# A change to a kernel

A Trainium2 kernel in raw Bass. Each change is traced through the code before it is run; then its result is given, and at the end why.

## The inputs

From the reference program:

~~~python
D_MODEL = 1024
BATCH = 1
SEQ = 256
DEPTH = 2
CTX_LEN = 256
GRID_W = 64
EPS = 1e-6
ADA_CHUNKS = 9
D_FF = 2816
FFN_RESIDUAL_WEIGHT = 0.5
D_MIX = D_MODEL
MLA_HEADS = 8
NOPE_DIM = 64
ROPE_DIM = 32
AXIS_DIM = ROPE_DIM // 2
QK_HEAD_DIM = NOPE_DIM + ROPE_DIM
V_HEAD_DIM = 64
Q_LORA = 384
KV_LORA = 256
ATT_WIDTH = MLA_HEADS * V_HEAD_DIM
ROPE_BASE = 10000.0
Q_BLOCK = 128
SG_GROUPS = 4
SG_GROUP_DIM = 64
SG_WIDTH = SG_GROUPS * SG_GROUP_DIM
CHUNK = 128
CONV_WIDTH = 256
CONV_K = 3
OFF_KV = Q_LORA
OFF_KPE = OFF_KV + KV_LORA
OFF_SG = OFF_KPE + ROPE_DIM
OFF_CONV = OFF_SG + 2 * SG_WIDTH
MIX_IN_DIM = OFF_CONV + 3 * CONV_WIDTH
HEAD_DIM = 64
D_MIX_2 = D_MODEL
D_MLSTM = D_MIX_2 // 2
D_NA = D_MIX_2 - D_MLSTM
H_MLSTM = D_MLSTM // HEAD_DIM
H_NA = D_NA // HEAD_DIM
N_GATE = 4 * H_MLSTM
D_IN = 4 * D_MLSTM + 3 * D_NA + N_GATE
MLSTM_CHUNK = 64
NA_ROWS_MAX = 8
NA_COLS = 16
D_FF_2 = 4 * D_MODEL
N_MOD = 6
F_BIAS_LO = 3.0
F_BIAS_HI = 6.0
_drawn_inputs = setup_inputs
def setup_inputs(seed=0):
    out = dict(first_inputs(seed))
    for name, value in second_inputs(seed + 1).items():
        if name != "x":
            out[name + "_2"] = value
    return out
def setup_inputs(seed=0):
    import zlib
    import numpy as np
    out = dict(_drawn_inputs(seed))
    spreads = {}
    factors = {'g_ffn1': 8.0,
     'g_mix': 5.236,
     'g_q_lat': 8.0,
     'g_kv_lat': 6.754,
     'g_q_head': 8.0,
     'g_k_head': 8.0,
     'g_sgu': 55.233,
     'b_spatial': 50.897,
     'g_out': 5.562,
     'g_ffn2': 8.0,
     'norm1_g_2': 6.916,
     'mlstm_norm_g_2': 64.0,
     'rpb_2': 50.088,
     'norm2_g_2': 4.84,
     'final_g_2': 8.116}
    for name, (base, spread) in spreads.items():
        noise = np.random.default_rng([zlib.crc32(name.encode()), seed]).standard_normal(out[name].shape)
        drawn = base * np.exp(spread * noise) if base else spread * noise
        out[name] = jnp.asarray(drawn.astype(out[name].dtype))
    for name, factor in factors.items():
        out[name] = (out[name] * factor).astype(out[name].dtype)
    return out
~~~

## The kernel

This version passes the check below. Parts that the changes do not touch are left out, as marked.

~~~python
from collections import namedtuple
from contextlib import ExitStack
import numpy as np
import concourse.bass as bass
from concourse import mybir
P = 128
D = 1024
DC = D // P
LAT, CTX = 256, 256
TOK = LAT + CTX
HALVES = ((0, LAT, 0), (LAT, TOK, 1))
EPS = 1e-6
GRID_W = 64
D_FF = 2816
PAIRS = D_FF // P
Q_LORA, KV_LORA, ROPE = 384, 256, 32
NOPE, QK, VD = 64, 96, 64
HEADS = 8
SG = 256
CONV = 256
QC, KC = Q_LORA // P, KV_LORA // P
ADA = (9, 9, 6, 6)
ADA_AT = tuple(sum(ADA[:l]) for l in range(4))
D_MLP = 4 * D
MC = D_MLP // P
# ... lines 26 to 32 left out
ATTN_BANK = 1
MIX_BANKS = (3, 2)
GATING_BANKS = (4, 5)
# ... lines 36 to 41 stand in the diff
               {"P1": 1, "P2": 2, "P3": 3, "P7": 6, "P5": 4, "P6": 7, "P4": 5})
FREE_WITH = {"P2": 1, "P3": 5, "P7": 2, "P5": 4, "P6": 6, "P4": 7}
FED_BANK = 7
IDLE_BANK = 3
FED_BESIDE = {("ffn1", 0): (5, 2), ("ffn2", 0): (5, 2), ("ffn1", 1): (5, 2), ("ffn2", 1): (4, 0), ("mlp", 2): (1, 2)}
FED_RING = 4
U_SWIGLU, U_DOWN = 2 * PAIRS, PAIRS
MIX_FM = QC + KC + 1 + 6 + 2
FM_BEFORE = QC + KC + 1
AT_GATE, AT_SGU, AT_KEYS, AT_QUERIES, AT_CV = FM_BEFORE, (FM_BEFORE + 2, FM_BEFORE + 4), FM_BEFORE + 3, FM_BEFORE + 5, FM_BEFORE + 8
CV_ORDER = ((1, 0), (2, 0), (1, 1), (2, 1), (0, 0), (0, 1))
CV_BEFORE, CV_HEADS = 1, 5
CV_BESIDE = len(CV_ORDER) - CV_BEFORE
AT_VALUES = AT_CV + CV_BEFORE
U_MIX = AT_VALUES + 1
UPS = tuple([("key", c) for c in range(4)] + [("rope", r) for r in range(2)] + [("nope", c) for c in range(4)])
# ... lines 58 to 74 left out
    at, off = {}, 0
    def put(key, width):
        nonlocal off
        at[key] = (off, width)
# ... lines 79 to 97 left out
    CONSTS[_name] = (_off, _w)
    _off += _w
N_CONSTS = _off
# ... lines 101 to 107 stand in the diff
class NormSpec:
    pass
def make_plan():
    count = dict.fromkeys(COUNTED, 0)
# ... lines 112 to 115 left out
    def phase(kind, **more):
        adds = more.pop("adds")
        ph = Phase(kind=kind, at=Counts(**count), **more)
# ... lines 119 to 122 left out
    def norm(what, chunks, tokens, pieces, shifted, layer):
        n = chunks * pieces
        wide = ({"norm2": "mlp"}.get(what, what), layer) in SEVEN
        ada = plan[-1].ada if plan[-1].kind == "down7" else 0
        return phase("norm", what=what, chunks=chunks, tokens=tokens, pieces=pieces, shifted=shifted, layer=layer,
                     ada=ada, adds=dict(ada=ada, fed=ada, sq=chunks, sum=1, std=1, rstd=1, scaled=4 if wide else n, nout=n if shifted else 0))
    def swiglu(layer, which, tokens):
        ada, beside_down = FED_BESIDE.get((which, layer), (0, 0))
        halves = tokens // LAT
        norm(which, DC, tokens, halves, True, layer)
        if (which, layer) in SEVEN:
            phase("up7", layer=layer, which=which, tokens=tokens, ada=ada, n=PAIRS,
# ... lines 135 to 141 stand in the diff
        phase("down", layer=layer, which=which, tokens=tokens, n=U_DOWN, src="hidden", glu_end=count["glu"],
              adds=dict(unit=U_DOWN, out=4 * U_DOWN, h=DC * halves))
    phase("ada", blocks=2, adds=dict(unit=2 * DC, ada=2))
    for l in range(2):
        tokens = TOK if l == 0 else LAT
        halves = tokens // LAT
# ... lines 148 to 150 left out
        phase("mix_in", layer=l, tokens=tokens, tiles=tiles,
              adds=dict(unit=U_MIX, acc=MIX_FM + tiles, evac=MIX_FM + tiles, up=len(UPS)))
# ... lines 153 to 158 left out
        phase("heads", layer=l, tokens=tokens, tiles=tiles,
              adds=dict(unit=CV_BESIDE, head=HEADS, headtile=HEADS * tiles))
# ... lines 161 to 163 left out
    for l in range(2, 4):
        tokens = TOK if l == 2 else LAT
        halves, tiles = tokens // LAT, tokens // P
        norm("norm1", DC, TOK, 2, True, l)
        phase("gates", layer=l, adds=dict(unit=1 + 2 * 4, gates=1))
        phase("pairs", layer=l, tokens=tokens, tiles=tiles, adds=dict(pair=HP, pairtile=2 * HP * tiles))
        phase("mix2", layer=l, which="mix2", tokens=tokens, n=U_OUT, adds=dict(unit=U_OUT, out=4, h=DC * halves))
        norm("norm2", DC, tokens, halves, True, l)
        if ("mlp", l) in SEVEN:
            ada, beside_down = FED_BESIDE["mlp", l]
# ... lines 174 to 180 stand in the diff
              adds=dict(unit=MC, out=4 * MC, h=DC * halves))
    norm("final", DC, LAT, 1, False, 4)
    return plan, count
PLAN, TOTAL = make_plan()
FED_MLP = next(ph.at.ada - 1 for ph in PLAN if ph.kind == "up7" and ph.which == "mlp")
FED = [ph.at.ada - 1 + b for ph in PLAN if ph.kind in ("up7", "swiglu", "norm") for b in range(ph.ada)]
def build(nc, stream, fed_w, pair_m, pair_n, na_bias, sg_w, masks, consts, params, xT, ctxT, ctx2T, outT):
    units = TOTAL["unit"]
    with ExitStack() as ctx:
        def sb(name, shape):
            return ctx.enter_context(nc.sbuf_tensor(name, shape, F32))
        def sem(name):
            return ctx.enter_context(nc.semaphore(name))
# ... lines 194 to 202 left out
        gate = sb("gate", [P, 16])
# ... lines 204 to 213 left out
        def carve(*shape):
            n = int(np.prod(shape))
            part = mix[:, mix_at[0]:mix_at[0] + n]
# ... lines 217 to 249 left out
        PS = ctx.enter_context(nc.psum_tensor("PS", [P, 8, 512], F32))
# ... lines 251 to 256 left out
        sq = arena[:, 24:32, :]
# ... lines 258 to 299 left out
        weights_used = sem("weights_used")
# ... lines 301 to 310 left out
        ada_done = sem("ada_done")
# ... lines 312 to 318 left out
        h_ready = sem("h_ready")
        norm_sq = sem("norm_sq")
# ... lines 321 to 326 left out
        dve_chain = sem("dve_chain")
# ... lines 328 to 359 left out
        seven_prep = sem("seven_prep")
        seven_comb = sem("seven_comb")
        seven_made = sem("seven_made")
# ... lines 363 to 368 stand in the diff
        pairn_in = sem("pairn_in")
        bias_in = sem("bias_in")
        gate_mm = sem("gate_mm")
# ... lines 372 to 448 left out
        def squares(ph):
            if ph.what == "norm1" and ph.layer == 3:
                return mix[:, 1280:5376].rearrange("p (c n) -> p c n", n=TOK)
            at = {"q_lat": 25, "kv_lat": 28, "sg": 21, "cv": 23, "attn": 0}.get(ph.what, 24)
            return arena[:, at:at + ph.chunks, :]
        def norm_bank(ph):
            before = [q for q in PLAN[:PLAN.index(ph)] if q.kind in ("down", "down7", "mix1", "mix2")]
# ... lines 456 to 460 left out
        def fed_block(ph, j):
            block, part = divmod(j - (3 if ph.kind == "swiglu" else 2), 4)
            return block if part == 3 and 0 <= block < ph.ada else None
        def fed_places(block):
            return (fed_sums2, fed_ring2) if FED[block] >= FED_MLP else (fed_sums, fed_ring)
        def made_at(ph, j, event):
# ... lines 467 to 472 stand in the diff
            else:
                bank, half = 3 * b + PLACE[product][0], PLACE[product][1]
            return PS[:, bank, half * HALF:(half + 1) * HALF]
        def hidden_halves(c):
            return hidden[:, c, 0:HALF], hidden[:, c, HALF:TOK]
        def sums_of(ph, j):
            if ph.kind == "down7":
                return [t[:, j % 2, half * HALF:(half + 1) * HALF] for t in (fold1, fold2) for half in range(2)]
            if ph.which == "mlp":
                return [*hidden_halves(2 * j), *hidden_halves(2 * j + 1)]
            return [sa[:, j % 2, 0:HALF], sa[:, j % 2, HALF:TOK], *hidden_halves(j)]
# ... lines 484 to 501 left out
        def h_wait(eng, ph, c):
            if ph.at.h == 0:
# ... lines 504 to 510 stand in the diff
            return [q for q in PLAN[:PLAN.index(ph)] if q.kind in ("down", "down7", "mix1", "mix2")][-1]
        gate_sums = nc.dram_tensor("gate_sums", (64, TOK), F32, kind="Internal").ap()
        block = ctx.enter_context(nc.Block())
        @block.sync
        def _(sp):
# ... lines 516 to 520 left out
            with sp.Fori(1, whole) as i:
                for s in range(RING):
                    sp.wait_ge(weights_used, i * RING + (s - RING + 2))
                    sp.dma_start(ring[:, s, :], stream[bass.ds(i * RING + s, 1)].rearrange("o p n -> p (o n)"))\
                        .then_inc(weights_in[s], 16)
            for u in range(whole * RING, units):
                sp.wait_ge(weights_used, u - RING + 2)
# ... lines 528 to 596 left out
        def _(pe):
# ... lines 598 to 601 left out
            def ada_units(ph, block, j, k, i=0, rounds=1):
# ... lines 603 to 605 left out
                for kk in range(2):
                    s = unit_in(ph.at.unit, j + kk, i, rounds)
                    for half in range(2):
# ... lines 609 to 611 left out
                        if half == 0:
                            m.then_inc(weights_used, 1)
                if k == DC - 2:
                    m.then_inc(ada_mm, 1)
            def fed_sum(ph, block, bank, free):
                pe.wait_ge(ada_done, free)
                pe.wait_ge(fed_used, DC * (ph.at.fed + block + 1))
# ... lines 619 to 623 left out
            def fed_turn(ph, block, bank, row, free):
                pe.wait_ge(ada_done, free)
# ... lines 626 to 633 left out
            def ada_turn(ph, block, i=0):
                banks = ADA_BANKS
                pe.wait_ge(ada_done, i + (ph.at.ada + block))
# ... lines 637 to 649 left out
            def norm(ph):
                s = norm_spec(ph)
                if ph == PLAN[1]:
                    return
                if ph.what == "attn":
# ... lines 655 to 661 stand in the diff
                    fed_sum(ph, 0, 5, ph.at.ada)
                else:
                    busy(IDLE_BANK, (512, 256))
                for n, q in enumerate(in_a_row(ph)):
# ... lines 666 to 670 left out
                    busy(IDLE_BANK, (512, 512))
            def busy(bank, columns):
                for n in columns:
# ... lines 674 to 685 stand in the diff
                spread(rstd[:, place, :], norm_spec(ph).bank, ph.tokens).then_inc(norm_spread, 1)
            def spread(src, bank, tokens):
                rows = tokens // 4
# ... lines 689 to 698 left out
            def fm_unit(s, bank, tokens, first=None, counted=True):
                for k in range(DC):
# ... lines 701 to 704 left out
                    if k == 0 and counted:
                        m.then_inc(weights_used, 1)
# ... lines 707 to 722 left out
            def up7(ph):
                last = PLAN[PLAN.index(ph) - 1]
                def product(j, name, made=None):
                    b, at = j % 2, unit_at(ph, j)
                    if name == "P1":
                        unit_in(ph.at.unit, at)
                        if j >= 2:
                            pe.wait_ge(seven_folded, ph.at.fold + j - 1)
                    if name == "P3":
                        pe.wait_ge(seven_prep, ph.at.prep + j + 1)
                        if j == 0:
                            pe.wait_ge(norm_out, last.at.nout + 2 * DC)
                    if name == "P4" and j:
                        pe.wait_ge(seven_folded, ph.at.fold + j)
                    if name in ("P7", "P5", "P6", "P4") and j < 2:
                        pe.wait_ge(seven_comb, ph.at.comb + ("P7", "P5", "P6", "P4").index(name) + 1)
                    s0, s1 = (ph.at.unit + at) % RING, (ph.at.unit + at + 1) % RING
                    out = region(b, name)
                    for k in range(4):
                        if j == 0 and name in ("P1", "P2"):
                            pe.wait_ge(norm_out, last.at.nout + k + 1 + 4 * (name == "P2"))
                        part = slice(k * P, (k + 1) * P)
                        upper = slice(512 + k * P, 512 + (k + 1) * P)
                        weights, moving = {
                            "P1": (ring[:, s0, part], xn[:, k, 0:HALF]),
                            "P2": (ring[:, s0, upper], xn[:, 4 + k, 0:HALF]),
                            "P3": (pair_s4[:, b, part], xn[:, 4 + k, HALF:TOK]),
                            "P7": (ring[:, s1, part], comb3[:, k, :]),
                            "P5": (pair_s1[:, b, part], xn[:, k, HALF:TOK]),
                            "P6": (pair_s2[:, b, part], comb2[:, k, :]),
                            "P4": (ring[:, s1, upper], comb4[:, k, :])}[name]
                        m = pe.matmul(out, weights, moving, start=k == 0, stop=k == 3)
                        if k == 0 and (name in ("P1", "P3") if j > 1 else
                                       (j, name) in ((0, "P1"), (0, "P3"), (1, "P5"), (1, "P4"))):
                            m.then_inc(weights_used, 1)
                    if name in ("P2", "P6", "P4"):
                        m.then_inc(seven_made, 1)
# ... lines 760 to 767 left out
                pe.wait_ge(ada_done, last.at.ada + last.ada)
                for j in range(2):
                    for name in ("P5", "P6", "P4"):
                        product(j, name)
                for j in range(2, ph.n):
# ... lines 773 to 775 left out
                    for name in PRODUCTS:
                        product(j, name)
                        if name == "P7" and block is not None:
# ... lines 779 to 785 stand in the diff
                    s1, s2, s4, t1, t2, t3, t4 = step_tiles(t)
                    b11, b12 = hidden_halves(2 * i)
                    b21, b22 = hidden_halves(2 * i + 1)
                    part = slice(np_ * P, (np_ + 1) * P)
# ... lines 790 to 819 stand in the diff
                                 start=k == 0, stop=True, skip_group_check=True)
            def mix2(ph):
                pe.wait_ge(pair_done, ph.at.pair + CREDIT)
# ... lines 823 to 825 left out
                for k in LATE_ROWS:
                    for m_ in range(DC):
                        m = mix2_row(ph, k, m_)
                        if k == 3:
                            if m_ in (0, 2, 4):
                                m.then_inc(weights_used, 1)
                        elif m_ % 2:
                            m.then_inc(out_ready, 1)
                        else:
                            m.then_inc(weights_used, 1)
            def down(ph):
                src = hidden
                head = ph.n % RING or RING
                def rows(i, k):
                    s = unit_in(ph.at.unit, k, i)
                    pe.wait_ge(glu_done, i * RING + (ph.glu_end - ph.n + k + 1))
                    for m_ in range(DC):
                        if isinstance(i, int) and k == 0 and m_ == 1:
                            pe.wait_ge(ada_done, ph.at.ada)
# ... lines 845 to 850 left out
                        if m_ == 0:
                            m.then_inc(weights_used, 1)
# ... lines 853 to 860 left out
            def mix_in(ph):
                q, kv, val, gat, sgn, cvn, hd = beside(ph)
                made = [0]
# ... lines 864 to 869 left out
                def gate_tile(t):
                    bank = bank_of(made[0])
                    s = [unit_in(ph.at.unit, AT_GATE + e) for e in range(2)]
                    for k in range(DC):
# ... lines 874 to 876 left out
                        if (t, k) in ((0, 0), (ph.tiles - 1, 4)):
                            m.then_inc(weights_used, 1)
# ... lines 879 to 882 left out
                pe.wait_ge(ada_done, q.at.ada)
# ... lines 884 to 891 left out
                unit = lambda j: unit_in(ph.at.unit, j)
                U = ph.at.up
                def up(n):
                    kind, c = UPS[n]
                    part = slice(c * P, (c + 1) * P)
                    if n >= 2:
                        pe.wait_ge(up_copied, U + n - 1)
                    if kind == "key":
                        weights = [ring[:, unit(AT_KEYS), k * 512:(k + 1) * 512] for k in range(KC)]
                    elif kind == "nope":
                        weights = [ring[:, unit(AT_QUERIES), k * 512:(k + 1) * 512] for k in range(2)]
                        weights.append(ring[:, unit(AT_QUERIES + 1), 0:512])
                    else:
                        weights = [ring[:, unit(AT_QUERIES + 1), 512 + k * 256:768 + k * 256] for k in range(2)]
                        weights.append(ring[:, unit(AT_QUERIES + 2), 0:256])
                    source, cols = (kvlat, TOK) if kind == "key" else (qlat, ph.tokens)
                    for k, w in enumerate(weights):
                        m = pe.matmul(PS[:, n % 2, 0:cols], w[:, part], source[:, k, 0:cols],
                                      start=k == 0, stop=k == len(weights) - 1)
                        if k == 0 and n in (0, 4):
                            m.then_inc(weights_used, 1)
# ... lines 913 to 1160 left out
            def gates(ph):
# ... lines 1162 to 1171 left out
                def product(mixer, name):
                    u0 = ph.at.unit + 1 + 4 * mixer
                    for u in {"P1": (0,), "P2": (1,), "P7": (2,), "P4": (3,)}.get(name, ()):
                        unit_in(u0, u)
                    a11, a12, s3, a22 = (ring[:, (u0 + u) % RING, :] for u in range(4))
                    s1, s2, s4 = value_s[mixer]
                    tokens, weights = {"P1": (xn[:, 0:4, 0:HALF], a11), "P2": (xn[:, 4:8, 0:HALF], a12),
                                       "P3": (xn[:, 4:8, HALF:TOK], s4), "P7": (comb3, s3), "P5": (value_t1, s1),
                                       "P6": (comb2, s2), "P4": (comb4, a22)}[name]
                    if name == "P3":
                        pe.wait_ge(v_prep, 2 * G + mixer + 1)
                    if name in ("P7", "P5", "P6", "P4") and mixer == 0:
                        pe.wait_ge(v_comb, 4 * G + ("P7", "P5", "P6", "P4").index(name) + 1)
                    if mixer:
                        if name == "P1":
                            pe.wait_ge(v_copied, 2 * G + 1)
                        else:
                            pe.wait_ge(v_summed, 14 * G + FREE_WITH[name])
                    for t in range(2):
                        for k in range(4):
                            m = pe.matmul(PS[:, VALUE_BANKS[mixer][name], t * 256:(t + 1) * 256],
                                          tokens[:, k, t * P:(t + 1) * P], weights[:, k * 256:(k + 1) * 256],
                                          start=k == 0, stop=k == 3)
                            if (mixer, name, k, t) == (0, "P1", 0, 0) or (mixer, name, t) == (1, "P1", 0) or \
                                    (mixer, name, t) == (1, "P4", 0) and k < 3:
                                m.then_inc(weights_used, 1)
                    m.then_inc(v_made, 1)
# ... lines 1199 to 1243 left out
            def pairs(ph):
# ... lines 1245 to 1303 left out
                def iteration(i, last):
                    step = DC // per
# ... lines 1306 to 1320 left out
                    def beside(spot):
# ... lines 1322 to 1324 left out
                        for k, m_ in rows[len(rows) * spot // spots:len(rows) * (spot + 1) // spots]:
                            m = mix2_row(after, k, m_)
                            if (k, m_) == rows[0]:
                                m.then_inc(weights_used, 1)
# ... lines 1329 to 1352 left out
            def mlp(ph):
# ... lines 1354 to 1369 left out
        def _(act):
            chain = [0]
            def link(ins):
                chain[0] += 1
                ins.then_inc(act_chain, 1)
                act.wait_ge(act_chain, chain[0])
# ... lines 1376 to 1381 left out
            def ada_copy(ph, block, i=0, bank=ADA_BANKS[0], row=0):
                act.wait_ge(ada_mm, i + (ph.at.ada + block))
                act.activation(adarow2[:, row, :], PS[:, bank, :], ACT.Copy).then_inc(ada_row, 1)
# ... lines 1385 to 1391 left out
            def square(ph, c):
                act.activation(squares(ph)[:, c, 0:ph.tokens], norm_spec(ph).src[:, c, 0:ph.tokens], ACT.Square)\
                    .then_inc(norm_sq, 1)
# ... lines 1395 to 1401 left out
                               scale=1.0 / s.dim).then_inc(norm_std, 1)
            def stats(ph):
                s = norm_spec(ph)
# ... lines 1405 to 1411 stand in the diff
                std_of(ph)
            def norm(ph):
                s = norm_spec(ph)
                if ph.what == "attn":
# ... lines 1416 to 1421 left out
                if before_seven(ph):
                    for a, b, cnd in s.pieces:
                        for c in range(ph.chunks):
                            if cnd == 0:
                                norm_copy(ph, c)
                            act.wait_ge(norm_scaled, ph.at.scaled + 2 * cnd + c // 4 + 1)
                            act.activation(s.dst[:, c, a:b], s.dst[:, c, a:b], ACT.Identity, bias=s.shift(c, cnd),
                                           scale=s.gain(c, cnd)).then_inc(norm_out, 1)
                elif ph.shifted:
                    n = 0
                    for c in range(ph.chunks):
                        norm_copy(ph, c)
                        for a, b, cnd in s.pieces:
                            n += 1
                            act.wait_ge(norm_scaled, ph.at.scaled + n)
                            act.activation(s.dst[:, c, a:b], s.dst[:, c, a:b], ACT.Identity, bias=s.shift(c, cnd))\
# ... lines 1438 to 1444 stand in the diff
                    act.wait_ge(seven_folding, ph.at.folding + j + 1)
                    act.activation(sa[:, j % 2, :], sa[:, j % 2, :], ACT.Silu).then_inc(silu_done, 1)
                for j in range(ph.n):
# ... lines 1448 to 1450 left out
                    copy7(ph, j)
                    if j and ph.which != "mlp":
                        silu(j - 1)
                if ph.which != "mlp":
                    silu(ph.n - 1)
            def down7(ph):
# ... lines 1457 to 1463 stand in the diff
                    if block is not None:
                        ada_copy(ph, block, bank=FED_BANK)
# ... lines 1466 to 1469 left out
            def mlp(ph):
# ... lines 1471 to 1476 left out
            def mix_in(ph):
# ... lines 1478 to 1486 left out
                def copy(to, tokens, how=ACT.Copy):
# ... lines 1488 to 1638 left out
            def pairs(ph):
# ... lines 1640 to 1701 left out
                def iteration(i, last):
                    step = 2 * DC // per
# ... lines 1704 to 1754 left out
        def _(dve):
            chain = [0, None, 0]
            def link(ins):
                chain[0] += 1
                ins.then_inc(dve_chain, 1)
                if chain[1] is None:
                    dve.wait_ge(dve_chain, chain[0])
                else:
                    dve.wait_ge(dve_chain, chain[1] * chain[2] + chain[0])
# ... lines 1764 to 1771 left out
            stt = dve.scalar_tensor_tensor
# ... lines 1773 to 1861 left out
            fed = [0, 0]
# ... lines 1863 to 1891 left out
            def mark(ins):
                chain[0] += 1
                ins.then_inc(dve_chain, 1)
                return chain[0]
            def marked(n):
                dve.wait_ge(dve_chain, n)
            def up7_prep(ph, j):
                s0, s1 = (weights_here(ph, unit_at(ph, j) + e) for e in range(2))
                if j >= 2:
                    dve.wait_ge(seven_made, made_at(ph, j - 2, 2))
                a11, a12, a21, a22 = ring[:, s0, 0:512], ring[:, s0, 512:], ring[:, s1, 0:512], ring[:, s1, 512:]
                w1, w2, w4 = pair_s1[:, j % 2, :], pair_s2[:, j % 2, :], pair_s4[:, j % 2, :]
                n = mark(tt(w1, a21, a22, ALU.add))
                tt(a21, a11, a21, ALU.subtract)
                marked(n)
# ... lines 1907 to 1917 stand in the diff
                    n = mark(tt(c21, p("P6"), c11, ALU.add))
                    tt(c11, p("P2"), c11, ALU.add)
                marked(n)
                n = mark(tt(c12, p("P5"), c21, ALU.add))
# ... lines 1922 to 1928 stand in the diff
                tt(c21, p("P4"), c22, ALU.add)
                tt(c22, p("P5"), c22, ALU.add).then_inc(seven_folded, 1)
            def up7_mult(ph, j):
                dve.wait_ge(seven_folded, ph.at.fold + j + 1)
                if ph.which == "mlp":
                    x = hidden[:, 2 * j:2 * j + 2, :]
                    stt(x, x, 0.0, x, ALU.max, ALU.mult).then_inc(glu_done, 1)
# ... lines 1936 to 1938 left out
            def up7(ph):
# ... lines 1940 to 1944 left out
                dve.wait_ge(seven_comb, ph.at.comb + 2)
                tt(comb2, b22, b12, ALU.subtract).then_inc(seven_comb, 1)
                dve.wait_ge(seven_comb, ph.at.comb + 3)
# ... lines 1948 to 1962 left out
            def down7_prep(ph, t):
                steps = ph.n // 2
                g, i = divmod(t, steps)
                s = weights_here(ph, t)
                dve.wait_ge(glu_done, ph.glu_end - (ph.n // 2 - i - 1 if ph.which == "mlp" else ph.n - 2 * i - 2))
                if t == 0:
                    dve.wait_ge(seven_made, 3 * ph.at.fold - 3)
# ... lines 1970 to 1976 stand in the diff
                b11, b12 = hidden_halves(2 * i)
                b21, b22 = hidden_halves(2 * i + 1)
                a11, a12, a21, a22 = (ring[:, s, 256 * q:256 * q + 256] for q in range(4))
                n1 = mark(tt(t1, b12, b11, ALU.subtract))
                m1 = mark(tt(w1, a21, a22, ALU.add))
# ... lines 1982 to 1984 left out
                n2 = mark(tt(t2, b22, t1, ALU.subtract))
                marked(m1)
                m2 = mark(tt(w2, w1, a11, ALU.subtract))
                marked(n2)
                tt(t4, b21, t2, ALU.subtract)
                marked(m2)
                tt(w4, a12, w2, ALU.subtract).then_inc(seven_prep, 1)
# ... lines 1992 to 2020 stand in the diff
                dve.wait_ge(ada_done, ADA_AT[ph.layer] + v + 2)
                if ph.at.h:
                    dve.wait_ge(h_ready, ph.at.h)
                link(dve.tensor_scalar(gate.rearrange("p (c j) -> p c j", j=2), mod_of(ph.layer, v), weight, None,
                                       ALU.mult))
            def down(ph):
                set_gate(ph)
                for m in range(DC):
                    dve.wait_ge(out_ready, ph.at.out + (4 * (ph.n - 1) if ph.kind == "down" else 0) + m // 2 + 1)
                    for a, b, cnd in HALVES[:ph.tokens // LAT]:
                        g = 2 * m + cnd
                        stt(h[:, m, a:b], PS[:, out_bank(m), a:b], gate[:, g:g + 1], h[:, m, a:b],
                            ALU.mult, ALU.add).then_inc(h_ready, 1)
            def mix_in(ph):
# ... lines 2035 to 2057 left out
                for half in range(n // 2):
                    part = v[:, half * 512:(half + 1) * 512]
# ... lines 2060 to 2126 left out
            def heads(ph):
# ... lines 2128 to 2131 left out
                part = lambda j, cb: cv[:, 2 * j + cb, 0:ph.tokens].rearrange("p (s t) -> p s t", s=hs)
# ... lines 2133 to 2217 left out
                    def add(n, out, name, other):
                        dve.wait_ge(v_made, done + PRODUCTS.index(name) + 1)
                        if n > 2:
                            dve.wait_ge(v_summed, done + n - 1)
                        tt(out, p(name), other, ALU.add).then_inc(v_summed, 1)
# ... lines 2223 to 2269 left out
            def pairs(ph):
# ... lines 2271 to 2321 left out
                def iteration(i, last):
# ... lines 2323 to 2330 left out
                    for n in range(per):
# ... lines 2332 to 2336 left out
                        if n < tiles:
                            part = memory_std[:, n * P:(n + 1) * P]
# ... lines 2339 to 2359 left out
            def mlp(ph):
# ... lines 2361 to 2451 left out
def layout(x, c, ctx, c_ctx, w_ada, b_ada, g_ffn1, w_ffn1_in, w_ffn1_out, g_mix, w_mix_in, g_q_lat, w_q_up, g_kv_lat,
# ... lines 2453 to 2456 left out
    ada = np.concatenate([unit_ada(w_ada[0]), unit_ada(w_ada[1]), unit_ada(w_ada_2[0]), unit_ada(w_ada_2[1])])
    pair_m, pair_n, na_bias, gate_units = [], [], [], []
    q_, k_, v_, o_, nq, nk, nv, gm = range(8)
    for l in range(2):
        w = np.split(w_in_2[l], np.cumsum([512] * 7), axis=1)
        gate = np.zeros((D, P), np.float32)
# ... lines 2463 to 2472 left out
    for ph in PLAN:
# ... lines 2474 to 2488 left out
        if ph.kind in ("down", "mix2"):
# ... lines 2490 to 2534 left out
    return dict(pair_m=np.concatenate(pair_m), pair_n=np.concatenate(pair_n), na_bias=np.concatenate(na_bias),
                masks=scan_masks(), stream=stream, fed_w=ada[FED].reshape(-1, P, UNIT), sg_w=sg_w, consts=consts,
                params=params,
                xT=np.ascontiguousarray(x[0].T), ctxT=np.ascontiguousarray(ctx[0].T),
                ctx2T=np.ascontiguousarray(ctx_2[0].T))
# ... lines 2540 to 2549 left out
~~~

## The check

Each version is built for the chip and then run in the instruction-level simulator with its race detector on. The run must end, and the outputs must be finite and agree with the reference within bounds. A version can fail by a data race, a semaphore race, a deadlock, NaN or inf, wrong values, a read of memory that it has not written, or a refusal by the build. The simulator fills memory that was never written with NaN and refuses most reads of bytes that still belong to an earlier tile. The race detector takes semaphore waits and drains, with what follows from them, as order. Queue order serves between TensorE's matmuls and transposes, except in the row-tile case below; on another engine it does not order a compute instruction's write after an earlier compute instruction's read, whatever the distance. It also counts as data races, when nothing orders them, two engines on one PSUM bank and 32-partition quadrant, reads included; two matmuls from different row tiles of one tiling mode into one bank and quadrant; and two Pool instructions in which different Q7 cores both read or both write the same 16 partitions, the cores being counted from each operand's start partition. A wait on an engine's compute instruction covers its earlier compute instructions. Most reads of SBUF or PSUM bytes last written under another tensor's name are refused, padding included.

## Change 1, to the kernel above

~~~diff
--- before.py
+++ after.py
@@ -36,6 +36,7 @@
 SEVEN = (("ffn1", 0), ("ffn2", 0), ("ffn1", 1), ("mlp", 2))
 HALF = TOK // 2
 PRODUCTS = ("P1", "P2", "P3", "P7", "P5", "P6", "P4")
+CLOSING = ("P1", "P6", "P7", "P5", "P4", "P3", "P2")
 PLACE = {"P1": (0, 0), "P2": (0, 1), "P3": (1, 0), "P7": (1, 1), "P5": (2, 0), "P6": (2, 1)}
 ADA_BANKS = (5, 6)
 VALUE_BANKS = ({"P1": 1, "P2": 2, "P3": 3, "P7": 4, "P5": 5, "P6": 6, "P4": 7},
@@ -101,7 +102,7 @@
 FIRST_CONSTS = CONSTS["rot1"][0]
 COUNTED = ("unit", "acc", "evac", "silu", "glu", "out", "h", "sq", "sum", "std", "rstd", "scaled", "nout", "ada",
            "sg", "up", "head", "headtile", "gates", "pair", "pairtile", "values",
-           "fed", "prep", "comb", "fold", "folding", "step")
+           "fed", "prep", "comb", "fold", "folding", "step", "dfold")
 Counts = namedtuple("Counts", COUNTED)
 Phase = namedtuple("Phase", ("kind", "at", "layer", "what", "tokens", "tiles", "blocks", "chunks", "pieces",
                              "shifted", "which", "n", "src", "glu_end", "ada"), defaults=(None,) * 12 + (0,))
@@ -135,7 +136,7 @@
                   adds=dict(unit=U_SWIGLU, fed=ada, silu=PAIRS, glu=PAIRS, ada=ada, prep=PAIRS, comb=4, fold=PAIRS,
                             folding=PAIRS))
             phase("down7", layer=layer, which=which, tokens=tokens, n=PAIRS, src="hidden", glu_end=count["glu"], ada=beside_down,
-                  adds=dict(unit=U_DOWN, h=DC * halves, prep=PAIRS, fold=4, step=PAIRS - 2))
+                  adds=dict(unit=U_DOWN, h=2 * DC, prep=PAIRS, dfold=4, step=PAIRS - 2))
             return
         phase("swiglu", layer=layer, which=which, tokens=tokens, ada=ada,
               adds=dict(unit=U_SWIGLU, acc=U_SWIGLU, silu=PAIRS, glu=PAIRS, ada=ada, fed=ada))
@@ -174,7 +175,7 @@
             phase("up7", layer=l, which="mlp", tokens=tokens, n=MC // 2, ada=ada,
                   adds=dict(unit=MC, ada=ada, fed=ada, glu=MC // 2, prep=MC // 2, comb=4, fold=MC // 2))
             phase("down7", layer=l, which="mlp", tokens=tokens, n=MC, src="hidden", glu_end=count["glu"],
-                  ada=beside_down, adds=dict(unit=MC, h=DC * halves, prep=MC, fold=4, step=MC - 2))
+                  ada=beside_down, adds=dict(unit=MC, h=2 * DC, prep=MC, dfold=4, step=MC - 2))
             continue
         phase("mlp", layer=l, tokens=tokens, adds=dict(unit=MC, acc=MC, silu=MC, glu=MC))
         phase("down", layer=l, which="mlp", tokens=tokens, n=MC, src="hidden", glu_end=count["glu"],
@@ -363,6 +364,8 @@
         seven_copied = sem("seven_copied")
         seven_folding = sem("seven_folding")
         seven_folded = sem("seven_folded")
+        down_made = sem("down_made")
+        down_copied = sem("down_copied")
         seven_step = sem("seven_step")
         masks_in = sem("masks_in")
         pairm_in = sem("pairm_in")
@@ -467,6 +470,13 @@
             if ph.kind == "up7" and j < 2:
                 return 3 * ph.at.fold + ((1, 3, 4), (2, 5, 6))[j][event]
             return 3 * (ph.at.fold + j) + event + 1
+        def down_at(ph, j, product):
+            return 7 * (ph.at.dfold + j) + CLOSING.index(product) + 1
+        def chunk_order(ph):
+            if ph.shifted or ph.what == "final":
+                if ph.at.h and last_down(ph).kind == "down7":
+                    return (1, 0, 3, 2, 5, 4, 7, 6)
+            return tuple(range(ph.chunks))
         def region(b, product, last_bank=6):
             if product == "P4":
                 bank, half = (6, b) if last_bank == 6 else (6 + b, 0)
@@ -504,7 +514,10 @@
                 eng.wait_ge(x_in, 32)
             else:
                 last = last_down(ph)
-                eng.wait_ge(h_ready, last.at.h + (c + 1) * (last.tokens // LAT))
+                if last.kind == "down7":
+                    eng.wait_ge(h_ready, last.at.h + 4 * (c // 2) + (2 if c % 2 else 4))
+                else:
+                    eng.wait_ge(h_ready, last.at.h + (c + 1) * (last.tokens // LAT))
                 if ph.layer == 2:
                     eng.wait_ge(ctx2_in, 16)
         def last_down(ph):
@@ -655,7 +668,7 @@
                     return attn_norm(ph)
                 pe.wait_ge(norm_std, ph.at.std)
                 if s.bank == 2 and s.src is h:
-                    pe.wait_ge(seven_folded, last_down(ph).at.fold + 3)
+                    pe.wait_ge(h_ready, last_down(ph).at.h + 12)
                 norm_sums(ph)
                 if ph.ada:
                     pe.wait_ge(h_ready, ph.at.h)
@@ -674,12 +687,14 @@
                     pe.matmul(PS[:, bank, 0:n], ident, cst[:, 0:n], start=True, stop=True)
             def norm_sums(ph, chunks=None):
                 s = norm_spec(ph)
-                for c in chunks or range(ph.chunks):
-                    pe.wait_ge(norm_sq, ph.at.sq + c + 1)
+                order = chunk_order(ph)
+                for n in chunks or range(ph.chunks):
+                    c = order[n]
+                    pe.wait_ge(norm_sq, ph.at.sq + n + 1)
                     for t in range(ph.tokens // P):
                         m = pe.matmul(PS[32 * t:32 * t + 32, s.bank, 0:P], ones[:, 0:32],
-                                      squares(ph)[:, c, t * P:(t + 1) * P], start=c == 0, stop=c == ph.chunks - 1)
-                if c == ph.chunks - 1:
+                                      squares(ph)[:, c, t * P:(t + 1) * P], start=n == 0, stop=n == ph.chunks - 1)
+                if n == ph.chunks - 1:
                     m.then_inc(norm_sum, 1)
             def norm_roots(ph, place):
                 pe.wait_ge(norm_rstd, ph.at.rstd + 1)
@@ -779,7 +794,7 @@
                             fed_turn(ph, block, FED_BANK, 0, ph.at.ada + block)
             def down7(ph):
                 steps = ph.n // 2
-                def half_step(g, i, np_):
+                def product(g, i, np_, name):
                     t = g * steps + i
                     s = unit_in(ph.at.unit, t)
                     pe.wait_ge(seven_prep, ph.at.prep + t + 1)
@@ -790,30 +805,48 @@
                     a11, a12, s3, a22 = (ring[:, s, 256 * q + np_ * P:256 * q + (np_ + 1) * P] for q in range(4))
                     weights = {"P1": (a11, b11), "P2": (a12, b21), "P3": (s4[:, part], b22), "P7": (s3, t3),
                                "P5": (s1[:, part], t1), "P6": (s2[:, part], t2), "P4": (a22, t4)}
-                    for name in PRODUCTS:
-                        if i == 0 and name == "P1":
-                            pe.wait_ge(seven_folded, ph.at.fold + (np_ - 1 if g == 0 else np_ + 1))
-                        if i == 0 and name == "P4" and g == 0:
-                            if np_ == 0:
-                                pe.wait_ge(seven_folded, ph.at.fold)
-                            else:
-                                pe.wait_ge(ada_done, ph.at.ada)
-                        m = pe.matmul(region(np_, name, 7), *weights[name],
-                                      start=i == 0 and name in ("P1", "P3", "P5", "P4"), stop=True,
-                                      skip_group_check=True)
-                        if np_ == (1 if i + 1 == steps else 0) and name == "P1":
+                    if i == 0 and name == "P1":
+                        if g:
+                            pe.wait_ge(h_ready, ph.at.h + 4 * (np_ + 1))
+                        else:
+                            pe.wait_ge(seven_folded, ph.at.fold + np_ - 1)
+                    if i == 0 and name == "P4" and g == 0:
+                        if np_ == 0:
+                            pe.wait_ge(seven_folded, ph.at.fold)
+                        else:
+                            pe.wait_ge(ada_done, ph.at.ada)
+                    return pe.matmul(region(np_, name, 7), *weights[name],
+                                     start=i == 0 and name in ("P1", "P3", "P5", "P4"), stop=True,
+                                     skip_group_check=True)
+                def half_step(g, i, np_):
+                    last, before = i + 1 == steps, np_ and i + 2 == steps
+                    for name in CLOSING if last or before else PRODUCTS:
+                        m = product(g, i, np_, name)
+                        if last:
+                            m.then_inc(down_made, 1)
+                        elif np_ == 0 and name == "P1" or before and name == "P2":
                             m.then_inc(weights_used, 1)
-                        if i + 1 == steps and name in ("P2", "P6", "P4"):
-                            m.then_inc(seven_made, 1)
-                    if np_ and i + 1 < steps:
-                        m.then_inc(seven_step, 1)
-                for g in range(2):
-                    for i in range(steps - 2):
-                        half_step(g, i, 0)
-                        half_step(g, i, 1)
-                    for np_ in range(2):
-                        half_step(g, steps - 2, np_)
-                        half_step(g, steps - 1, np_)
+                        elif np_ and name == ("P3" if before else "P4"):
+                            m.then_inc(seven_step, 1)
+                def last_steps(np_):
+                    for name in CLOSING:
+                        m = product(1, steps - 2, np_, name)
+                        if np_ == 0 and name == "P1" or np_ and name == "P2":
+                            m.then_inc(weights_used, 1)
+                        if np_ and name == "P3":
+                            m.then_inc(seven_step, 1)
+                        product(1, steps - 1, np_, name).then_inc(down_made, 1)
+                for i in range(steps - 2):
+                    half_step(0, i, 0)
+                    half_step(0, i, 1)
+                for np_ in range(2):
+                    half_step(0, steps - 2, np_)
+                    half_step(0, steps - 1, np_)
+                for i in range(steps - 2):
+                    half_step(1, i, 0)
+                    half_step(1, i, 1)
+                last_steps(0)
+                last_steps(1)
             def mix2_row(ph, k, m_):
                 return pe.matmul(PS[:, out_bank(m_), 0:ph.tokens],
                                  ring[:, unit_in(ph.at.unit, k), m_ * P:(m_ + 1) * P], merged2[:, k, 0:ph.tokens],
@@ -1405,7 +1438,7 @@
                 if ph.at.sum:
                     act.wait_ge(norm_sum, ph.at.sum)
                 link(act.activation(root_table[:, :], eps[0:1, :], ACT.Sqrt))
-                for c in range(ph.chunks):
+                for c in chunk_order(ph):
                     if s.src is h:
                         h_wait(act, ph, c)
                     square(ph, c)
@@ -1438,7 +1471,7 @@
                                 .then_inc(norm_out, 1)
             def copy7(ph, j):
                 act.wait_ge(seven_made, made_at(ph, j, 0))
-                act.activation(sums_of(ph, j)[2 if ph.kind == "up7" and ph.which != "mlp" else 0],
+                act.activation(sums_of(ph, j)[2 if ph.which != "mlp" else 0],
                                region(j % 2, "P1"), ACT.Copy).then_inc(seven_copied, 1)
             def up7(ph):
                 def silu(j):
@@ -1457,7 +1490,8 @@
                 for j in range(4):
                     if j > 1:
                         act.wait_ge(h_ready, ph.at.h + 4 * (j - 1))
-                    copy7(ph, j)
+                    act.wait_ge(down_made, down_at(ph, j, "P1"))
+                    act.activation(sums_of(ph, j)[0], region(j % 2, "P1"), ACT.Copy).then_inc(down_copied, 1)
             def swiglu(ph):
                 for j in range(PAIRS):
                     block = fed_block(ph, j)
@@ -1907,11 +1941,11 @@
                 link(tt(w2, w1, a11, ALU.subtract))
                 tt(w4, a12, w2, ALU.subtract).then_inc(seven_prep, 1)
             def fold7(ph, j):
-                p = lambda name: region(j % 2, name, 7 if ph.kind == "down7" else 6)
+                p = lambda name: region(j % 2, name)
                 c11, c12, c21, c22 = sums_of(ph, j)
                 dve.wait_ge(seven_copied, ph.at.fold + j + 1)
                 dve.wait_ge(seven_made, made_at(ph, j, 1))
-                if ph.kind == "up7" and ph.which != "mlp":
+                if ph.which != "mlp":
                     tt(c11, p("P2"), c21, ALU.add)
                     n = mark(tt(c21, p("P6"), c21, ALU.add))
                 else:
@@ -1922,7 +1956,7 @@
                 m = mark(tt(c22, p("P7"), c21, ALU.add))
                 marked(n)
                 ins = tt(c12, p("P3"), c12, ALU.add)
-                if ph.kind == "up7" and ph.which != "mlp":
+                if ph.which != "mlp":
                     ins.then_inc(seven_folding, 1)
                 marked(m)
                 dve.wait_ge(seven_made, made_at(ph, j, 2))
@@ -1970,7 +2004,7 @@
                 elif t < 3:
                     dve.wait_ge(seven_made, 3 * ph.at.fold)
                 elif t - 2 == steps - 1:
-                    dve.wait_ge(seven_made, made_at(ph, 1, 2))
+                    dve.wait_ge(down_made, down_at(ph, 1, "P2"))
                 else:
                     dve.wait_ge(seven_step, ph.at.step + (t - 2) + (1 if t - 2 < steps else 0))
                 w1, w2, w4, t1, t2, t3, t4 = step_tiles(t)
@@ -1992,29 +2026,54 @@
             def down7(ph):
                 steps = ph.n // 2
                 set_gate(ph)
-                def update(j):
-                    dve.wait_ge(seven_folded, ph.at.fold + j + 1)
-                    for e, (n, (a, b, cnd)) in enumerate((2 * j + k, half) for k in range(2) for half in HALVES):
+                def close(j):
+                    p = lambda name: region(j % 2, name, 7)
+                    copy, t, u2, u3 = sums_of(ph, j)
+                    def made(name):
+                        dve.wait_ge(down_made, down_at(ph, j, name))
+                    def add(part, k, half):
+                        n, (a, b, cnd) = 2 * j + k, HALVES[half]
                         g = 2 * n + cnd
-                        stt(h[:, n, a:b], sums_of(ph, j)[e], gate[:, g:g + 1], h[:, n, a:b], ALU.mult, ALU.add)\
-                            .then_inc(h_ready, 1)
+                        return stt(h[:, n, a:b], part, gate[:, g:g + 1], h[:, n, a:b], ALU.mult, ALU.add)
+                    made("P1")
+                    n11 = mark(add(p("P1"), 0, 0))
+                    dve.wait_ge(down_copied, ph.at.dfold + j + 1)
+                    made("P6")
+                    link(tt(u2, p("P6"), copy, ALU.add))
+                    made("P7")
+                    n3 = mark(tt(u3, p("P7"), u2, ALU.add))
+                    made("P5")
+                    n2 = mark(tt(t, p("P5"), u2, ALU.add))
+                    marked(n3)
+                    n22 = mark(add(u3, 1, 1))
+                    n21 = mark(add(u3, 1, 0))
+                    marked(n2)
+                    n12 = mark(add(t, 0, 1))
+                    marked(n22)
+                    add(p("P5"), 1, 1).then_inc(h_ready, 1)
+                    made("P4")
+                    marked(n21)
+                    add(p("P4"), 1, 0).then_inc(h_ready, 1)
+                    made("P3")
+                    marked(n12)
+                    add(p("P3"), 0, 1).then_inc(h_ready, 1)
+                    made("P2")
+                    marked(n11)
+                    add(p("P2"), 0, 0).then_inc(h_ready, 1)
                 feeds = 2 if ph.ada else 0
                 for t in range(1, steps):
                     down7_prep(ph, t)
                     feed(feeds)
-                fold7(ph, 0)
+                close(0)
                 down7_prep(ph, steps)
-                fold7(ph, 1)
+                close(1)
                 down7_prep(ph, steps + 1)
-                update(0)
-                update(1)
                 for t in range(steps + 2, 2 * steps):
                     down7_prep(ph, t)
                     if t < 19:
                         feed(feeds)
-                for j in range(2, 4):
-                    fold7(ph, j)
-                    update(j)
+                close(2)
+                close(3)
             def set_gate(ph):
                 v, weight = {"ffn1": (2, 0.5), "mix": (5, 1.0), "ffn2": (8, 0.5), "mix2": (2, 1.0),
                              "mlp": (5, 1.0)}[ph.which]
~~~

### Trace

1. The hunks, in order.
- `CLOSING`: a new product order P1, P6, P7, P5, P4, P3, P2.
- `COUNTED` gains `dfold`; both `down7` phases add `dfold=4` in place of `fold=4`, and `h=2 * DC` = 16.
- Two new semaphores, `down_made` and `down_copied`.
- `down_at`: `7 * (dfold + j) + index + 1`. `chunk_order`: (1,0,3,2,5,4,7,6) after a `down7`.
- `h_wait`: after a `down7`, `4 * (c // 2) + 2` for odd c and `+ 4` for even c.
- PE `norm`: the bank 2 wait moves to `h_ready` at `h + 12`. `norm_sums` follows `chunk_order`.
- PE `down7`: new orders, `down_made` on each last matmul, `weights_used` and `seven_step` moved; banks 0 to 7.
- ACT: squares in `chunk_order`; the P1 copy waits on `down_made` and increments `down_copied`.
- DVE: `fold7` loses its `down7` cases; `down7_prep` waits on `down_made`; `close(j)` replaces `fold7` and `update`.

2. Counts, for ffn1 of layer 0: n = 22, steps = 11, `dfold` = 0.
- `down_made`: `half_step(0,10,0)`, `half_step(0,10,1)`, `last_steps(0)` and `last_steps(1)` give 7 each, 28 in all, which is `7 * 4`.
- `weights_used`, g = 0: i = 0..8 give 9; i = 9 gives P1 at np 0 and P2 at np 1. The total is 11, and g = 1 gives 11 likewise, so 22 = `U_DOWN`. P2 is last in `CLOSING`, so the second increment sits on the last matmul that reads unit 9.
- `seven_step`: i = 0..9 at np 1 give 10 a group, 20 = `PAIRS - 2`.
- `h_ready`: four a `close`, 16.
- `seven_made`, `seven_copied` and `seven_folded` are no longer incremented in `down7`, and `fold` no longer counts there, so `3 * ph.at.fold` still agrees.
No matmul gets two increments: the `elif` chain and the distinct names in `last_steps` see to that.

3. Can the waits cycle? `close(0)` needs `half_step(0,10,0)`, which needs `seven_prep` 11, given by `down7_prep` t = 10 before `close(0)`. Prep 11 waits for `seven_step` 10, from P3 of (0,9,1); P2 after it uses `a12, b21`, no step tile. `close(1)` needs (0,10,1), whose prep is already given. PE at g = 1, i = 0 waits for `seven_prep` 12 and `h_ready` h+4, then h+8, given by `close(0)` and `close(1)`. Prep 12 waits for `down_made` 14. Prep 13 waits for `step + 11`, from (1,0,1). The last, prep 21, waits for `step + 19`, from (1,8,1), ahead of `last_steps`. ACT at j = 2, 3 waits for h+4 and h+8. Every wait has a giver upstream.

4. Accumulation flags. `start` is set only at i = 0, where the order is `PRODUCTS`. P1, P3 and P5 precede P2, P7 and P6 in their banks. The Trainium skill, "PSUM — Partial Sum Buffer", allows the first flag on the first matmul of a bank alone when the groups use disjoint columns; here the halves are 0:256 and 256:512. The new order applies at i = 9 and 10 only, so the flags hold.

5. Arithmetic of `close`. u2 = P6+P1, u3 = P7+u2, t = P5+u2. Piece (0,0) gets P1+P2, (0,1) gets t+P3, (1,0) gets u3+P4 and (1,1) gets u3+P5. The printed lines of `fold7` build the same four sums. Each second add waits on the mark of the first (`n22`, `n21`, `n12`, `n11`). The increments come in the order (1,1), (1,0), (0,1), (0,0), so chunk 2j+1 is whole at +2 and chunk 2j at +4, as `h_wait` expects. Each `stt` has at most one PSUM tensor input, the form `down` uses, and one is the limit.

6. Banks at j = 0, from `PLACE`: bank 0 holds P1 and P2, bank 1 holds P3 and P7, bank 2 holds P5 and P6, and bank 6 holds P4. `down_made` values are P1 1, P6 2, P7 3, P5 4, P4 5, P3 6, P2 7. The earlier code raised `seven_made` after P2, P6 and P4, when each bank was finished, and the DVE read bank 0 only after `seven_copied`.

Are ACT and DVE kept apart on bank 0 now? ACT runs `act.wait_ge(down_made, down_at(ph, j, "P1"))`, value 1, then reads `region(j % 2, "P1")`. DVE runs `made("P1")`, also value 1, then `n11 = mark(add(p("P1"), 0, 0))`, which reads the same region. The line `dve.wait_ge(down_copied, ...)` comes after that add. ACT has no `h_ready` wait for j ≤ 1, and nothing printed makes it wait on `dve_chain`. Both engines read bank 0 with no order between them. The same page of the Trainium skill counts a ScalarE read against a VectorE read on one bank and quadrant as a collision, and the check counts it as a data race.

7. Does PE stay out of the banks being read? After P1, `half_step(0,10,0)` goes on to P6, P7, P5, P4, P3 and P2. The waits in `product` on `h_ready`, `seven_folded` and `ada_done` apply at i = 0 only; at i = 10 there remain `unit_in` and `seven_prep` 11, given before `close(0)`.
- The P2 matmul writes `PS[:, 0, 256:512]`, unordered with the ACT and DVE reads of `PS[:, 0, 0:256]`.
- `tt(u2, p("P6"), ...)` at value 2 reads bank 2, which P5 (value 4) writes.
- `tt(u3, p("P7"), ...)` at value 3 reads bank 1, which P3 (value 6) writes.
Disjoint columns of one bank and quadrant still collide. The pattern repeats at j = 1 on banks 3 to 5, and in `last_steps` two matmuls follow per name. These are three more unordered pairs for each j.

8. Reuse in SBUF. The `copy` tile for j = 2 is written after h+4, which follows the linked read in `close(0)`. `u2`, `u3` and `t` are rewritten in `close(2)` after waits on `n3`, `n2`, `n22`, `n21` and `n12`, which cover their readers. The marks close this.

9. Norms. ACT squares chunk 1 first at h+2 and counts `norm_sq` by position n; PE waits for `n + 1` and reads `order[n]`. `start` and `stop` follow n. The bank 2 wait at h+12 follows `close(2)`, the last reader of banks 0 to 2. The DVE side of the norm and the callers that pass `chunks` are left out.

10. Weighing. Counts, liveness, flags and arithmetic close in steps 2 to 5, 8 and 9. The unordered pairs of steps 6 and 7 do not depend on timing, since no semaphore path links them on any schedule. They arise at the first `close(0)`, in ffn1 of layer 0. The first should be bank 0, ACT's copy of P1 against the DVE's add of P1, with the P2, P5 and P3 matmuls close behind. The forecast is that the race detector reports a PSUM bank conflict there, before any output is compared.

Verdict before the run: it fails with a data race (chance of passing: 5 in 100).

### Result

The version failed with a data race.

~~~text
PsumBankConflict: PSUM bank conflict (core 0): DVE READ(PS) and the earlier PE WRITE(PS) both use PSUM bank 0, partitions 0-31, and nothing orders them: the earlier instruction is PE instruction #872 and engine DVE is only synchronized with PE instructions through #866.
Prior Instruction I-2047 :  PE Matmult wait:S[seven_prep]>=33 out=[dt.float32@PS_set+256:[[4096, 128], [1, 256]]] in=[dt.float32@arena_set+10752:[[16384, 128], [1, 256]], dt.float32@ring_set+6400:[[8192, 128], [1, 128]]] start_tensor_calc=False stop_tensor_calc=True tile_size=(128, 128) tile_position=(0, 0)  update:S[down_made]++1
Current Instruction I-16666 : DVE TensorScalarPtr wait:S[down_made]>=1 out=[dt.float32@h_set:[[4096, 128], [1, 256]]] in=[dt.float32@PS_set:[[4096, 128], [1, 256]], dt.float32@gate_set:[[16, 128], [1, 1]], dt.float32@h_set:[[4096, 128], [1, 256]]] op0=AluOpType.mult reverse0=False op1=AluOpType.add reverse1=False apply_transpose=False is_tensor_scalar_addr=False is_scalar_tensor_tensor=True is_tensor_tensor_scan=False negate_second_output=False  update:S[dve_chain]++1
~~~

## Trying a fix

Step 7, first bullet: the DVE add waiting for `down_made` 1 covers PE through #866, P1, while #872, P2, writes bank 0 at column 256. Banks must close before reading, at j = 1 and in `last_steps` too; step 6 adds `down_copied` before the DVE's first read.

~~~diff
--- before.py
+++ after.py
@@ -37,5 +37,5 @@
 HALF = TOK // 2
 PRODUCTS = ("P1", "P2", "P3", "P7", "P5", "P6", "P4")
-CLOSING = ("P1", "P6", "P7", "P5", "P4", "P3", "P2")
+CLOSING = ("P1", "P2", "P6", "P5", "P7", "P3", "P4")
 PLACE = {"P1": (0, 0), "P2": (0, 1), "P3": (1, 0), "P7": (1, 1), "P5": (2, 0), "P6": (2, 1)}
 ADA_BANKS = (5, 6)
@@ -821,16 +821,16 @@
                 def half_step(g, i, np_):
                     last, before = i + 1 == steps, np_ and i + 2 == steps
-                    for name in CLOSING if last or before else PRODUCTS:
+                    for name in CLOSING if last else CLOSING[::-1] if before else PRODUCTS:
                         m = product(g, i, np_, name)
                         if last:
                             m.then_inc(down_made, 1)
-                        elif np_ == 0 and name == "P1" or before and name == "P2":
+                        elif np_ == 0 and name == "P1" or before and name == "P1":
                             m.then_inc(weights_used, 1)
-                        elif np_ and name == ("P3" if before else "P4"):
+                        elif np_ and name == ("P6" if before else "P4"):
                             m.then_inc(seven_step, 1)
                 def last_steps(np_):
                     for name in CLOSING:
                         m = product(1, steps - 2, np_, name)
-                        if np_ == 0 and name == "P1" or np_ and name == "P2":
+                        if np_ == 0 and name == "P1" or np_ and name == "P4":
                             m.then_inc(weights_used, 1)
                         if np_ and name == "P3":
@@ -1491,5 +1491,5 @@
                     if j > 1:
                         act.wait_ge(h_ready, ph.at.h + 4 * (j - 1))
-                    act.wait_ge(down_made, down_at(ph, j, "P1"))
+                    act.wait_ge(down_made, down_at(ph, j, "P2"))
                     act.activation(sums_of(ph, j)[0], region(j % 2, "P1"), ACT.Copy).then_inc(down_copied, 1)
             def swiglu(ph):
@@ -2005,5 +2005,5 @@
                     dve.wait_ge(seven_made, 3 * ph.at.fold)
                 elif t - 2 == steps - 1:
-                    dve.wait_ge(down_made, down_at(ph, 1, "P2"))
+                    dve.wait_ge(down_made, down_at(ph, 1, "P4"))
                 else:
                     dve.wait_ge(seven_step, ph.at.step + (t - 2) + (1 if t - 2 < steps else 0))
@@ -2036,13 +2036,12 @@
                         g = 2 * n + cnd
                         return stt(h[:, n, a:b], part, gate[:, g:g + 1], h[:, n, a:b], ALU.mult, ALU.add)
-                    made("P1")
+                    made("P2")
+                    dve.wait_ge(down_copied, ph.at.dfold + j + 1)
                     n11 = mark(add(p("P1"), 0, 0))
-                    dve.wait_ge(down_copied, ph.at.dfold + j + 1)
-                    made("P6")
+                    made("P5")
                     link(tt(u2, p("P6"), copy, ALU.add))
-                    made("P7")
+                    n2 = mark(tt(t, p("P5"), u2, ALU.add))
+                    made("P3")
                     n3 = mark(tt(u3, p("P7"), u2, ALU.add))
-                    made("P5")
-                    n2 = mark(tt(t, p("P5"), u2, ALU.add))
                     marked(n3)
                     n22 = mark(add(u3, 1, 1))
@@ -2055,8 +2054,6 @@
                     marked(n21)
                     add(p("P4"), 1, 0).then_inc(h_ready, 1)
-                    made("P3")
                     marked(n12)
                     add(p("P3"), 0, 1).then_inc(h_ready, 1)
-                    made("P2")
                     marked(n11)
                     add(p("P2"), 0, 0).then_inc(h_ready, 1)
~~~

Each bank is closed before ACT or DVE reads it, and bank 0 passes from ACT to DVE through `down_copied`. In the step before last, reversed `CLOSING` puts `seven_step` on P6, the last tile reader, and `weights_used` on P1, the last unit reader. In `last_steps`, P4 now gives `weights_used`; `seven_step` stays on P3, and no printed prep depends on that value. Totals and arithmetic stay. The left-out norm code and tile placement remain the main risk. Chance of passing: 77 in 100.

The patched version passed the check.

The pass confirms the cause and that counts, marks and tiles still agree in the simulator; the patched version was not run on a chip. It cures the fault: each bank is finished before a read, and ACT's copy precedes the DVE's. Given up is the early add of P1, and u3 now waits for P3. In `last_steps` `seven_step` on P3 precedes P4, which still reads t4; no printed wait uses that count alone. No hunk was tested alone.

## Why change 1 failed

The rule comes from the Trainium skill, "PSUM — Partial Sum Buffer": two engines on one bank and quadrant need order, even on disjoint columns. Before the change, `copy7` waited on `seven_made` raised at P2, when bank 0 was finished, and the DVE read that bank only after `seven_copied`. A chip would be harmed too: by that page, where the accesses overlap in time the run ends with status 1004 and reads return mostly wrong data (not run).

The trace in hindsight. Step 7 decided it, naming the P2 matmul against the DVE read of bank 0. Step 10 ranked the wrong pair first: "ACT's copy of P1 against the DVE's add". Step 7's "three more unordered pairs" is four: P2 against ACT, P2 against the DVE, P5 and P3 each against a DVE read. The ACT against DVE pair of step 6 and the bank 1 and 2 pairs stand in the failing code but were not reported; the patched version has none of them. Step 9 noted left-out lines on the DVE side of the norm and did not rest on them.

To carry over. When a change reorders matmuls or signals per product so that PSUM results are read earlier, list the products that share each bank and quadrant and check that every read there is ordered with every TensorE write: after it, or before it by a wait of TensorE on the read. Closing the bank before the read, as the patch does, is one way and not the only one. Check too that ScalarE and VectorE accesses to one bank and quadrant are ordered with each other.
